# A change to a kernel

A Trainium2 kernel in raw Bass. Each change is traced through the code before it is run; then its result is given, and at the end why.

## The inputs

From the reference program:

~~~python
D_MODEL = 1024
BATCH = 1
SEQ = 256
DEPTH = 2
N_META = 16
BLK = 128
PAD = BLK - N_META
ROPE_THETA = 10000.0
EPS = 1e-6
NEG = -1e30
FOX_HEADS = 8
FOX_DH = 64
MLA_HEADS = 8
MLA_NOPE = 64
MLA_ROPE = 32
MLA_V = 64
MLA_QLORA = 384
MLA_KVLORA = 256
SWA_HEADS = 8
SWA_KV_HEADS = 2
SWA_DH = 64
WINDOW = 128
BRANCH_W = 512
N_BRANCH = 3
SPLIT_SIZES = (
    FOX_HEADS * FOX_DH, FOX_HEADS * FOX_DH, FOX_HEADS * FOX_DH, FOX_HEADS, BRANCH_W,
    MLA_QLORA, MLA_KVLORA, MLA_ROPE, BRANCH_W,
    SWA_HEADS * SWA_DH, SWA_KV_HEADS * SWA_DH, SWA_KV_HEADS * SWA_DH, BRANCH_W,
    N_BRANCH * D_MODEL,
)
N_IN = sum(SPLIT_SIZES)
MIX_W = D_MODEL // 4
N_BRANCH_2 = 4
CHUNK = 64
ROPE_BASE = 10000.0
CONV_K = 4
RET_HEADS = 4
RET_DK = MIX_W // RET_HEADS
RET_DV = MIX_W // RET_HEADS
SSD_HEADS = 4
SSD_P = MIX_W // SSD_HEADS
SSD_N = 128
SSD_GROUPS = 2
SSD_CONV_CH = MIX_W + 2 * SSD_GROUPS * SSD_N
GLA_HEADS = 4
GLA_DK = MIX_W // (2 * GLA_HEADS)
GLA_DV = MIX_W // GLA_HEADS
def setup_inputs(seed=0):
    out = dict(first_inputs(seed))
    for name, value in second_inputs(seed + 1).items():
        if name != "x":
            out[name + "_2"] = value
    return out
def setup_inputs(seed=0):
    import zlib
    import numpy as np
    out = dict(_drawn_inputs(seed))
    spreads = {}
    factors = {'norm_g': 3.106,
     'g_cq': 8.0,
     'g_ckv': 6.299,
     'sinks': 5.607,
     'ret_norm_g_2': 20.437,
     'ssd_conv_b_2': 3.099,
     'ssd_norm_g_2': 11.948,
     'gla_b_alpha_2': 3.5,
     'gla_norm_g_2': 21.0,
     'ml_conv_b_2': 7.532,
     'ml_b_i_2': 64.0,
     'ml_norm_g_2': 22.315,
     'final_norm_g_2': 7.742,
     'ffn_norm_g_2': 6.651}
    for name, (base, spread) in spreads.items():
        noise = np.random.default_rng([zlib.crc32(name.encode()), seed]).standard_normal(out[name].shape)
        drawn = base * np.exp(spread * noise) if base else spread * noise
        out[name] = jnp.asarray(drawn.astype(out[name].dtype))
    for name, factor in factors.items():
        out[name] = (out[name] * factor).astype(out[name].dtype)
    return out
~~~

## The kernel

This version passes the check below. Parts that the changes do not touch are left out, as marked.

~~~python
from contextlib import ExitStack
import numpy as np
import concourse.bass as bass
from concourse import mybir
F32 = mybir.dt.float32
F32R = mybir.dt.float32r
U32 = mybir.dt.uint32
ALU = mybir.AluOpType
ACT = mybir.ActivationFunctionType
AX = mybir.AxisListType
P = 128
D = 1024
KT = D // P
DEPTH = 2
META = 16
SEQ = 256
TA = META + SEQ
EPS = 1e-6
NEG = -1e30
THETA = 10000.0
SLOT = 2080
NSLOT = 4
NHIGH = 2
AHEAD = NHIGH * 2
TT = [(0, META), (META, P), (META + P, P)]
KEYS = [(0, P), (P, P), (2 * P, META)]
HEADS = 8
LV = [64, 32, 16, 8, 4, 2, 1]
FF = 2816
EXPERTS = 8
NF = FF // P
GROUP = 64
HEAVY = 2
ROOMS = [2 * GROUP if 0 < r <= HEAVY else GROUP for r in range(EXPERTS)]
TURN = [0, 3, 1, 4, 5, 2, 6, 7]
PASSES = max(-(-min(SEQ, 2 * SEQ // max(r, 1)) // n) for r, n in enumerate(ROOMS))
W2B = 384
PAIRS = 4
RAW = 3 * PAIRS
HI = 4
FIRST = RAW + HI
HALF = NF // 2
UPS = EXPERTS * HALF
TILES = 3 * UPS
def up_tile(g, half):
    return 2 * g + half if g < 2 else 4 + 3 * (g - 2) + half
def down_tile(d):
# ... lines 48 to 54 stand in the diff
    f = np.float32
    cols, parts = {}, []
    def put(name, a):
        full = np.zeros((P, a.shape[1]), f)
        full[:a.shape[0]] = a
        at = sum(x.shape[1] for x in parts)
        cols[name] = (at, a.shape[1])
        parts.append(full)
    def rotation(n, half, lo):
        r = np.zeros((n, n), f)
        for base in range(lo, n, 2 * half):
            for i in range(half):
                r[base + half + i, base + i] = -1.0
                r[base + i, base + half + i] = 1.0
        return r
    def angles(half, n):
        inv = f(THETA) ** (-np.arange(half, dtype=f) / f(half))
        return np.arange(n, dtype=f)[None, :] * inv.astype(f)[:, None]
    i = np.arange(P)
    put("ident", np.eye(P, dtype=f))
    put("ones", np.ones((P, P), f))
    put("rot64", rotation(P, 32, 0))
    a64 = np.tile(angles(32, TA), (4, 1))
    put("cos64", np.cos(a64))
    put("sin64", np.sin(a64))
    shared = sum(x.shape[1] for x in parts)
    put("rot32", rotation(P, 16, 0))
    a32 = np.tile(angles(16, TA), (8, 1))
    put("cos32", np.cos(a32))
    put("sin32", np.sin(a32))
    for name, window in (("causal", TA), ("band", P)):
        m = np.zeros((P, 0), f)
        for q0, nq in TT:
            rel = (q0 + i)[:, None] - np.arange(q0 + nq)[None, :]
            m = np.concatenate([m, np.where((rel >= 0) & (rel < window), 0, NEG).astype(f)], 1)
        put(name, m)
    first = sum(x.shape[1] for x in parts)
    put("blk64", np.kron(np.eye(2, dtype=f), np.ones((64, 64), f)))
    rel = np.arange(SEQ)[None, :] - i[:, None]
    put("segmask", np.where(rel >= 0, 0, NEG).astype(f))
    place = np.arange(1, GROUP + 1)
    put("iota", np.tile(np.concatenate([place, place]).astype(f), (P, 1)))
    put("slots", np.tile(np.arange(1, P + 1, dtype=f), (P, 1)))
    put("lead", np.tile(np.arange(8, 0, -1, dtype=f) + 8.0 * P * P * (np.arange(EXPERTS) == 0), (P, 1)))
    put("expert", np.tile(np.arange(EXPERTS, dtype=f), (P, 1)))
    put("room", np.tile(np.array(ROOMS, f), (P, 1)))
    put("first", np.tile(np.arange(8, 0, -1, dtype=f), (P, 1)))
    lg = np.log1p(-np.exp2(-5.0 - np.arange(4)))
    put("decay", np.concatenate([np.where(rel >= 0, np.exp(np.maximum(rel, 0) * g), 0) for g in lg], 1).astype(f))
    put("sel", np.kron(np.eye(4, dtype=f), np.ones((1, P), f)))
    put("selpair", np.kron(np.eye(4, dtype=f), np.ones((1, 64), f)))
    levels = [np.eye(P, dtype=f)]
    for s in LV:
        levels.append(((i[:, None] // (2 * s) == i[None, :] // (2 * s)) & (i[:, None] // s % 2 == 0)
                       & (i[None, :] // s % 2 == 1)).astype(f))
    put("levels", np.concatenate(levels, 1))
    return cols, np.concatenate(parts, 1), shared, first
def build(nc, a, consts, out, events):
    ccols, _, c_shared, c_first = constants()
    with ExitStack() as ctx:
        new = {}
        limit = nc.sbuf_bytes_remaining // 4 - 16
        n_low = (NSLOT + NHIGH) * SLOT + 2 * KT * TA
        with nc.sbuf_tensor("memr", [P, n_low], F32R) as memr:
            pass
        mem_low = ctx.enter_context(nc.sbuf_tensor("mem_low", [P, n_low], F32))
        at_ring = -(-(n_low + 2 * KT * TA + 2 * TA + 4 + c_shared + 80 + 8 * TA + 32) // 8) * 8
        first_block = max(c_first - c_shared + 36 * TA, 6144 + NF * SEQ)
        at_tail = -(-(at_ring + first_block + sum(n for _, n in ccols.values()) - c_first + 620) // 8) * 8
        at_squares = n_low + KT * TA
        with nc.sbuf_tensor("below_squares", [P, at_squares - n_low], F32):
            with nc.sbuf_tensor("memr_squares", [P, KT * TA], F32R) as memr_squares:
                pass
        with nc.sbuf_tensor("below_ring", [P, at_ring - n_low], F32):
            with nc.sbuf_tensor("memr_ring", [P, at_tail - at_ring], F32R) as memr_ring:
                pass
            with nc.sbuf_tensor("mem_ring", [P, at_tail - at_ring], F32) as mem_ring:
                pass
            with nc.sbuf_tensor("below_tail", [P, at_tail - at_ring], F32):
                with nc.sbuf_tensor("memr_tail", [P, limit - at_tail], F32R) as memr_tail:
# ... lines 135 to 145 left out
        def carve(*shape):
# ... lines 147 to 149 left out
            assert top[0] <= limit and (first >= n_low or top[0] <= n_low), (first, n, limit)
# ... lines 151 to 172 left out
        assert top[0] == n_low
        x = carve(KT, TA)
        at_sq = top[0]
        assert at_sq == at_squares
# ... lines 177 to 207 left out
        assert top[0] <= at_sq + KT * TA
# ... lines 209 to 220 left out
        assert top[0] <= after_z
# ... lines 222 to 225 left out
        assert (mark, upper) == (at_ring, at_tail)
# ... lines 227 to 251 left out
        assert top[0] <= at_conv
# ... lines 253 to 263 left out
        assert top[0] <= after_z
# ... lines 265 to 281 left out
        single, single_r = [], []
        for i in range(2, 5):
            single.append(mem_ring[:, 2048 * i:2048 * (i + 1)])
            single_r.append(carve_both(2048)[1])
        htok = [carve(D)]
        assert top[0] <= after_z
        top[0] = -(-(after_z + ccols["decay"][0] - c_first) // 8) * 8
        single.append(mem_ring[:, top[0] - at_ring:top[0] - at_ring + 2048])
        single_r.append(carve_both(2048)[1])
        assert top[0] <= after_z + c_all - c_first
        top[0] = 0
        assert len(pair_r) == len(single_r) == PAIRS
# ... lines 294 to 299 left out
        assert len(hi_r) == HI
# ... lines 301 to 308 left out
        assert top[0] <= ring_end
        top[0] = at_h + D
        he_l = high_places(KT, P)[1]
        assert top[0] <= at_hh
# ... lines 313 to 315 left out
        assert top[0] <= n_low
# ... lines 317 to 319 left out
        by_rank = rank_work[:, 6, 40:48].bitcast(mybir.dt.int32)
# ... lines 321 to 340 left out
        def at(name, *key):
            return family(name), events.get((name, *key), 1)
# ... lines 343 to 356 left out
        def full(eng, *name):
            n = unit[name]
            eng.wait_ge(*at(f"acc_full{n % 2}", *name))
# ... lines 360 to 368 left out
        class Steps:
            def __init__(self, eng, own):
                self.eng, self.own, self.last = eng, own, None
# ... lines 372 to 375 left out
            def settle(self):
                if self.last:
                    self.eng.wait_ge(*self.last)
        pcol, pcol2, param_dmas = {}, {}, []
        def pput(name, n):
            pcol[name] = sum(k for _, k in pcol.values()), n
            assert sum(pcol[name]) <= par.shape[1], pcol[name]
# ... lines 383 to 454 left out
        def scores2(pe, l, i):
# ... lines 456 to 458 left out
            elif l == 0:
# ... lines 460 to 579 left out
                pe.wait_ge(*at("pt_act", g - 2))
            c = first_row(g // 24)
            p, bank, side = sm[g % 2], TB[g % 2], XB[0:META, 2 * P * (g % 2):2 * P * (g % 2 + 1)]
            for q0, nq in TT:
                if not q0 and c:
                    continue
                ins = pe.transpose(bank[0:min(P, q0 + nq), q0:q0 + nq], p[0:nq, c:c + min(P, q0 + nq)],
                                   const("ident", nq)[:, 0:nq])
                if q0 == META:
                    ins = pe.transpose(side[:, 0:P], p[:, c + P:c + P + META], const("ident"))
                if q0 > META:
                    ins = pe.transpose(bank[:, TA:TA + P], p[:, c + P:c + 2 * P], const("ident"))
                    ins = pe.transpose(side[:, P:2 * P], p[:, c + 2 * P:c + TA], const("ident"))
                c += q0 + nq
            ins.then_inc(*sig("pt_full", g))
        def pv_pair(pe, g):
            kind, hd = g % 24 // 8, g % 8
            for i in (g, g + 1):
                pe.wait_ge(*at("pt_act", i))
                pe.wait_ge(*at("pt_dve", i))
            if g >= 2:
                pe.wait_ge(*at("y_ready", g // 2 - 1))
            lo = first_row(g // 24)
            for t, nk, q0, n in ((0, P, lo, TA - lo), (1, P, TA - P, P), (1, META, P - META, 32), (2, META, 2 * P - META, 32)):
                for i in range(2):
                    v, v0 = ((vf, 64 * (hd + i)), (vm, 64 * (hd + i)), (vw, 64 * (hd // 4)))[kind]
                    main, rest = ptm[(g + i) % 4], ptx[(g + i) % 4]
                    rhs = main[:, q0 if t == 0 else TA:][:, 0:n] if nk == P else rest[0:META, 32 * (t - 1):32 * t]
                    ins = pe.matmul(OB[64 * i:64 * i + 64, q0:q0 + n], v[0:nk, t, v0:v0 + 64], rhs,
                                    start=(t == 0), stop=(t == 2), skip_group_check=True)
            ins.then_inc(*sig("o_full", g // 2))
        def rope_tile(name):
            return 2 * (name[0] == "rk") + name[2]
        def first_row(l):
            return META if l == DEPTH - 1 else 0
        def branch_slots(n):
            return range(4 * (n % 2), 4 * (n % 2) + 4)
        def merged_slot(j):
            return (j + 4) % KT
        def turns(eng, body):
            n = eng.alloc_register("passes_left")
            eng.reg_mov(n, 1)
            def learn():
                eng.wait_ge(*at("passes_known"))
                eng.reg_mov(n, eng.value_load(passes[0:1, :], min_val=1, max_val=PASSES))
            with eng.Fori(0, n) as p:
                body(p, learn)
        def tile_done(p, n):
            return family("m_done"), p * (TILES + FIRST) + n + 1 + FIRST
        def gained(k):
            return (asc, tsc)[k // 4][:, k % 4, 0:T]
        token_root, token_scale, token_sum = route[:, 17, 8:10], route[:, 17, 10:12], route[:, 17, 12:14]
        flat_h = h.rearrange("p a b -> p (a b)")
        gain_row, square_out = flat_h[:, 0:D], [flat_h[:, D + i * T:D + (i + 1) * T] for i in range(4)]
        def heavy(i):
            return ROOMS[TURN[i]] > GROUP
        def parts(i):
            return 2 if heavy(i) else 1
        def heavy_before(i):
            return sum(heavy(k) for k in range(i))
        def pair_of(g):
            return g if g < PAIRS + HI // 2 else (g - PAIRS - HI // 2) % PAIRS
        def raw_tile(n, singles=single, pairs=pair, rest=(wide_hi[:, 0:4096], last_raw)):
            g, j = TILE_ORDER[n]
            if j == 2:
                return singles[g % PAIRS]
            k = pair_of(g)
            if k > PAIRS:
                return rest[1][j]
            return (rest[0] if k == PAIRS else pairs[k])[:, 2048 * j:2048 * (j + 1)]
        def raw_tile_r(n):
            return raw_tile(n, single_r, pair_r)
        def raw_loaded(p, n):
            g, j = TILE_ORDER[n]
            if j == 2:
                return family(f"m_down{g % PAIRS}"), 16 * (p * UPS // PAIRS + g // PAIRS + 1)
            k = pair_of(g)
            if k >= PAIRS:
                last = max(range(k - PAIRS, len(chunks), NSLOT))
                s, before = at(f"w_loaded{k - PAIRS}", last)
# ... lines 660 to 665 stand in the diff
            return TB[o % 2][:, o // 2 * T:o // 2 * T + T] if t else (*SB, XB, OB)[o][:, 0:T]
        def last_quarter(o):
            return (0, 2, 1, 3)[o]
        def moe_pe(pe, logit, open_group):
            def tokens(c):
                for t in range(2):
                    for k in range(4):
                        ins = pe.transpose(YB[2 * t + c][:, k * P:(k + 1) * P], gained(4 * c + k)[:, t * P:(t + 1) * P],
                                           const("ident"))
                    ins.then_inc(*sig("htok_full", t, c))
            tokens(0)
            logit(KT - 1)
            pe.wait_ge(*at("squares_added", ("ffn", 1), False))
            for t in range(2):
                ins = pe.matmul(XB[:, t:t + 1], sq[:, 0, t * P:(t + 1) * P], const("ones")[:, 0:1], start=True, stop=True)
            ins.then_inc(*sig("token_sums", 0))
            tokens(1)
            pe.wait_ge(*at("chosen"))
            pe.sem_inc(family("m_done"), HI)
            sel0, sel1, tri = route[:, 4, 0:8], route[:, 4, 8:16], act_e[:, 0, 0:P]
            bank = open_group(("place",))
            for i, (c, lhsT, rhs, last) in enumerate(((0, tri, sel0, True), (8, const("ones"), sel0, False), (8, tri, sel1, True),
                                                      (16, const("ones"), sel0, False), (16, const("ones"), sel1, True))):
                ins = pe.matmul(bank[:, c:c + 8], lhsT, rhs, start=(i == 0), stop=last, skip_group_check=True)
            ins.then_inc(*sig(f"acc_full{unit['place',] % 2}", "place"))
            pe.wait_ge(*evacuated("place"))
            def gather(p, i):
                n = parts(i) * GROUP
                pe.wait_ge(family("m_pall"), p * EXPERTS + i + 1)
                for j in range(KT):
                    if i == 0 and j % 4 == 0:
                        for t in range(2):
                            pe.wait_ge(*at("htok_high", t, j // 4))
                    for t in range(2):
                        ins = pe.matmul((XB, OB)[j // 4][:, j % 4 * n:(j % 4 + 1) * n], htok[t][:, j * P:(j + 1) * P],
                                        pall[i % 2][:, t, 0:n], start=(t == 0), stop=(t == 1))
                    if j % 4 == 3:
                        ins.then_inc(family("m_picked"), 1)
            def gates_in(p, i):
                if i == 0:
                    pe.wait_ge(*at("gates_known"))
                for t in range(2):
                    ins = pe.matmul(OB[:, 0:1], pall[i % 2][:, t, :], gate_rank[:, t, TURN[i]:TURN[i] + 1],
                                    start=(t == 0), stop=(t == 1))
                ins.then_inc(family("m_gates"), 1)
            def slot_turn(p, i):
                if i + 1 < EXPERTS:
                    pe.wait_ge(family("m_he"), p * 2 * EXPERTS + 2 * i + 4)
                else:
                    pe.wait_ge(family("m_added"), p * 4 * EXPERTS + 4 * i)
                for t in range(2):
                    ins = pe.transpose(XB[:, t * P:(t + 1) * P], pall[i % 2][:, t, :], const("ident"))
                ins.then_inc(family("m_gt_full"), 1)
            def up(p, g):
                i, c = divmod(g, HALF)
                if g >= 2:
                    pe.wait_ge(family("m_hidden"), p * UPS + g - 1)
                for half in range(2):
                    n = up_tile(g, half)
                    if c == 0:
                        pe.wait_ge(family("m_he"), p * 2 * EXPERTS + 2 * i + (half + 1 if heavy(i) else 2))
                    if heavy(i):
                        pe.wait_ge(*split_done(p, n))
                        high, low = hi_r[SPLIT.index(n) % HI], raw_tile_r(n)
                        for k in range(4):
                            kk = 4 * half + k
                            for j, (h_, w_) in enumerate(((he_h, high), (he_h, low), (he_l, high))):
                                ins = pe.matmul(ACC[g % 2][:, :], h_[:, kk, :], w_[:, 512 * k:512 * k + 512],
                                                start=(kk == 0 and j == 0), stop=(kk == KT - 1 and j == 2))
                    else:
                        pe.wait_ge(*raw_loaded(p, n))
                        for k in range(4):
                            kk = 4 * half + k
                            for f in range(2):
                                ins = pe.matmul(ACC[g % 2][64 * f:64 * f + 64, 0:2 * P], he[i % 2][:, kk, :],
                                                raw_tile(n)[:, 512 * k + 256 * f:512 * k + 256 * (f + 1)],
                                                start=(kk == 0), stop=(kk == KT - 1), skip_group_check=True)
                    ins.then_inc(family("m_done"), 1)
            def turn(p, g):
                pe.wait_ge(family("m_hidden"), p * UPS + g + 1)
                for f in range(parts(g // HALF)):
                    ins = pe.transpose(TB[g % 2][:, f * P:(f + 1) * P], act_e[:, g % 2, f * P:(f + 1) * P], const("ident"))
                ins.then_inc(family("m_turned"), 1)
            def down(p, d):
                i, c = divmod(d, HALF)
                n = down_tile(d)
                pe.wait_ge(family("m_act"), p * UPS + d + 1)
                if c == 0 and i:
                    pe.wait_ge(family("m_y"), p * EXPERTS + i)
                if heavy(i):
                    pe.wait_ge(*split_done(p, n))
                    pe.wait_ge(family("m_act_low"), p * HEAVY * HALF + heavy_before(i) * HALF + c + 1)
                    high, low = hi_r[SPLIT.index(n) % HI], raw_tile_r(n)
                    for f in range(2):
                        for half in range(2):
                            at_ = f * D + 512 * half
                            for j, (a_, w_) in enumerate(((act_h, high), (act_h, low), (act_l, high))):
                                ins = pe.matmul(SB[half][:, :], a_[:, d % 2, f * P:(f + 1) * P], w_[:, at_:at_ + 512],
                                                start=(c == 0 and f == 0 and j == 0),
                                                stop=(c == HALF - 1 and f == 1 and j == 2))
                else:
                    pe.wait_ge(*raw_loaded(p, n))
                    for f in range(2):
                        for half in range(2):
                            ins = pe.matmul(SB[0][64 * half:64 * half + 64, :], act_t[:, d % 2, GROUP * f:GROUP * (f + 1)],
                                            raw_tile(n)[:, f * D + 512 * half:f * D + 512 * half + 512],
                                            start=(c == 0 and f == 0), stop=(c == HALF - 1 and f == 1),
                                            skip_group_check=True)
                ins.then_inc(family("m_done"), 1)
            def scatter(p, i, q):
                last = i == EXPERTS - 1
                if q == 0:
                    if not last:
                        pe.wait_ge(family("m_slot_gate"), p * EXPERTS + i + 2)
                    pe.wait_ge(family("m_gt"), p * EXPERTS + i + 1)
                    pe.wait_ge(family("m_y"), p * EXPERTS + i + 1)
                elif not last:
                    pe.wait_ge(family("m_added"), p * 4 * EXPERTS + 4 * i + 2)
                for j in range(2):
                    for half in range(2):
                        bank, c = spread_bank(i, q, half)[:, j * T:(j + 1) * T], (2 * q + j) * P
                        if heavy(i):
                            ins = pe.matmul(bank, ye[:, half, c:c + P], gt[:, :], start=True, stop=True)
                        else:
                            ins = pe.matmul(bank, ye[64 * half:64 * half + 64, 0, c:c + P], gt[64 * half:64 * half + 64, :],
                                            start=True, stop=True, skip_group_check=True)
                ins.then_inc(family("m_scattered"), 1)
            def turn_out(p, o):
                r = last_quarter(o)
                pe.wait_ge(family("m_added"), p * 4 * EXPERTS + 4 * (EXPERTS - 1) + o + 1)
                if o >= 2:
                    pe.wait_ge(family("m_out_squares"), p * 8 + 2 * o - 2)
                for t in range(2):
                    for j in range(2):
                        ins = pe.transpose(out_part(t, o)[:, j * P:(j + 1) * P], x2[:, 2 * r + j, t * P:(t + 1) * P], const("ident"))
                    ins.then_inc(family("m_out_full"), 1)
            def body(p, learn):
                gather(p, 0)
                for g in range(UPS + 2):
                    i, c = divmod(g, HALF)
                    if g == 2 * HALF:
                        learn()
                    if g < UPS:
                        up(p, g)
                    if g == 0:
                        gates_in(p, 0)
                    if 1 <= g <= UPS:
                        turn(p, g - 1)
                    if g >= 2:
                        down(p, g - 2)
                    if 3 <= c < 5 and i:
                        scatter(p, i - 1, c - 3)
                    if c == 8 and i + 1 < EXPERTS:
                        if i:
                            pe.wait_ge(family("m_added"), p * 4 * EXPERTS + 4 * i)
                        gather(p, i + 1)
                    if c == 10:
                        slot_turn(p, i)
                        if i + 1 < EXPERTS:
                            gates_in(p, i + 1)
                for q in range(2):
                    scatter(p, EXPERTS - 1, q)
                for o in range(4):
                    turn_out(p, o)
                pe.wait_ge(family("m_out_sums"), p + 1)
                pe.wait_ge(family("m_out_gained"), p * 4 + 4)
                pe.sem_inc(family("m_done"), FIRST)
            turns(pe, body)
# ... lines 834 to 863 stand in the diff
                                .then_inc(raw_loaded(p, n)[0], 16)
                    else:
                        sp.dma_start(wide_hi[:, 0:4096] if k == PAIRS else pair[k], weights(expert, i, c, 0))\
                            .then_inc(raw_loaded(p, n)[0], 16)
                    if n == 2 * TILES // EXPERTS:
                        learn()
                        sp.dma_start(gain_row, a["final_norm_g_2"].rearrange("(r d) -> r d", r=1).broadcast_to((P, D)))\
                            .then_inc(family("m_gain_row"), 16)
            turns(sp, body)
        def moe_act(act):
            A, cp = nc.scalar.activation, nc.scalar.copy
            act.wait_ge(*at("token_sums", 0))
            A(token_root, XB[:, 0:2], ACT.Sqrt, bias=eps[:, 0:1], scale=1.0 / D).then_inc(*sig("token_root", 0))
            act.wait_ge(*at("token_scale", 0))
            for c in range(2):
                for t in range(2):
                    act.wait_ge(*at("htok_full", t, c))
                    A(htok[t][:, 512 * c:512 * c + 512], YB[2 * t + c][:, :], ACT.Identity, scale=token_scale[:, t:t + 1])\
                        .then_inc(*sig("htok_high", t, c))
            act.wait_ge(*at("top_diff"))
            A(route[:, 7, 0:2], route[:, 6, 0:2], ACT.Exp).then_inc(*sig("top_exp"))
            def high(p, n):
                at_ = SPLIT.index(n)
                act.wait_ge(*raw_loaded(p, n))
                act.wait_ge(*tile_done(p, SPLIT[at_ - HI] if at_ >= HI else FIRST - 1))
                cp(hi_r[at_ % HI], raw_tile(n)).then_inc(family("m_high"), 1)
            def expert_in(p, i):
                if heavy(i):
                    for j in range(2):
                        act.wait_ge(family("m_picked"), p * 2 * EXPERTS + 2 * i + j + 1)
                        cp(he_h[:, 4 * j:4 * j + 4, :], (XB, OB)[j][:, :].rearrange("p (k c) -> p k c", k=4))\
                            .then_inc(family("m_he_high"), 1)
                else:
                    act.wait_ge(family("m_picked"), p * 2 * EXPERTS + 2 * i + 1)
                    cp(he[i % 2][:, 0:4, :], XB[:, 0:4 * GROUP].rearrange("p (k c) -> p k c", k=4)).then_inc(family("m_he"), 1)
            def y_out(p, i):
                act.wait_ge(*tile_done(p, down_tile(HALF * i + HALF - 1)))
                for half in range(parts(i)):
# ... lines 902 to 907 stand in the diff
                        learn()
                    if s == 0:
                        expert_in(p, 0)
                    if s < UPS and heavy(i):
                        high(p, up_tile(s, 0))
                        high(p, up_tile(s, 1))
                    if 1 <= s <= UPS:
                        g, n = s - 1, parts((s - 1) // HALF)
                        act.wait_ge(*tile_done(p, up_tile(g, 1)))
# ... lines 917 to 922 stand in the diff
                        expert_in(p, i + 1)
                    if s >= 2:
                        n = parts((s - 2) // HALF)
                        act.wait_ge(family("m_turned"), p * UPS + s - 1)
                        cp((act_h if n == 2 else act_t)[:, s % 2, 0:n * P], TB[s % 2][:, 0:n * P]).then_inc(family("m_act"), 1)
                        if c == 0 and i:
                            act.wait_ge(family("m_gt_full"), p * EXPERTS + i)
                            cp(gt, XB[:, 0:T]).then_inc(family("m_gt"), 1)
                        if n == 2:
                            high(p, down_tile(s - 2))
                A(stat[0:1, 1, 14:15], eps[0:1, 0:1], ACT.Sqrt)
                y_out(p, EXPERTS - 1)
                for o in range(4):
                    for t in range(2):
                        if o >= 2:
                            act.wait_ge(family("m_out_squares"), p * 8 + 2 * o + t - 3)
                        act.wait_ge(family("m_out_full"), p * 8 + 2 * o + t + 1)
                        A(square_out[2 * (o % 2) + t], out_part(t, o), ACT.Square,
                          accum_out=route[:, 16, 4 * t + o:4 * t + o + 1]).then_inc(family("m_out_squares"), 1)
                act.wait_ge(family("m_out_sums"), p + 1)
            turns(act, body)
        def moe_dve(dve, st):
            V = nc.vector
            S3, TS, TTn = V.scalar_tensor_tensor, V.tensor_scalar, V.tensor_tensor
            def both(i):
                return route[:, i, :].rearrange("p (t e) -> p t e", t=2)
            lt, eq, oh1, oh2, sel, gate, pos = both(0), both(1), both(2), both(3), both(4), both(5), both(8)
            m1, m2, dd, fm = route[:, 9, 0:2], route[:, 10, 0:2], route[:, 6, 0:2], route[:, 11, 0:2]
            def wide(v):
                return v.unsqueeze(2).broadcast_to((P, 2, 8))
            dve.wait_ge(*at("logits"))
            st.settle()
            st(V.tensor_copy(lt, OB[:, 0:16].rearrange("p (t e) -> p t e", t=2)))
            def first_max(best, onehot):
                st.settle()
                st(V.tensor_reduce(best, lt, AX.X, ALU.max))
                st.settle()
                st(TTn(eq, lt, wide(best), ALU.is_equal))
                st.settle()
                for t in range(2):
                    st(TTn(eq[:, t, :], eq[:, t, :], const("first"), ALU.mult))
                st.settle()
                st(V.tensor_reduce(fm, eq, AX.X, ALU.max))
                st.settle()
                st(TTn(onehot, eq, wide(fm), ALU.is_equal))
                st.settle()
            first_max(m1, oh1)
            st(TS(act_e[:, 0, 0:P], const("segmask")[:, 0:P], 0.0, None, ALU.is_equal))
            dve.wait_ge(*at("token_root", 0))
            st(V.reciprocal(token_scale, token_root), sig("token_scale", 0))
            st(S3(out=lt, in0=oh1, scalar=NEG, in1=lt, op0=ALU.mult, op1=ALU.add))
            first_max(m2, oh2)
            st(TTn(sel, oh1, oh2, ALU.add), sig("chosen"))
            st(TTn(dd, m2, m1, ALU.subtract))
            st.settle()
            st(TTn(dd, dd, token_scale, ALU.mult), sig("top_diff"))
            def table(i):
                return rank_work[:, i, :].rearrange("p (a b) -> p a b", a=EXPERTS)
            def down_rows(v):
                return v.unsqueeze(2).broadcast_to((P, EXPERTS, EXPERTS))
            def along(v):
                return v.unsqueeze(1).broadcast_to((P, EXPERTS, EXPERTS))
            key, rank, tot, tot_rank, over, over2, by_rank_f = \
                (rank_work[:, 6, 8 * i:8 * i + 8] for i in (0, 1, 2, 3, 4, 6, 7))
            most, over3 = rank_work[:, 7, 32:38], rank_work[:, 7, 40:48]
            def place(p, i):
                if i >= 2:
                    dve.wait_ge(family("m_gt_full"), p * EXPERTS + i - 1)
                for t in range(2):
                    ins = TS(pall[i % 2][:, t, :], const("slots" if heavy(i) else "iota"),
                             pos_rank[:, t, TURN[i]:TURN[i] + 1], None, ALU.is_equal)
                ins.then_inc(family("m_pall"), 1)
            b = full(dve, "place")
            st(TTn(pos, sel, b[:, 0:16].rearrange("p (t e) -> p t e", t=2), ALU.mult))
            st(S3(out=key, in0=b[:, 16:24], scalar=8.0, in1=const("lead"), op0=ALU.mult, op1=ALU.add))
            st(V.tensor_copy(tot, b[:, 16:24]), free("place"))
            st.settle()
            for t in range(2):
                ins = TS(pall[0][:, t, :], const("iota"), pos[:, t, 0:1], None, ALU.is_equal)
            ins.then_inc(family("m_pall"), 1)
# ... lines 1003 to 1008 left out
            st(TTn(table(2), table(1), along(const("expert")), ALU.mult))
# ... lines 1010 to 1020 left out
            st(V.tensor_copy(by_rank, by_rank_f))
# ... lines 1022 to 1043 left out
            st(TTn(passes, most[:, 2:3], most[:, 5:6], ALU.add), sig("passes_known"))
# ... lines 1045 to 1047 left out
            assert PASSES == 4
            def low(p, n):
                at_ = SPLIT.index(n)
                dve.wait_ge(family("m_high"), p * len(SPLIT) + at_ + 1)
                TTn(raw_tile_r(n), raw_tile(n), hi_f[at_ % HI], ALU.subtract).then_inc(family("m_split"), 1)
# ... lines 1053 to 1078 left out
            def body(p, learn):
                for s in range(UPS + 2):
                    i, c = divmod(s, HALF)
                    if s == 2 * HALF:
# ... lines 1083 to 1085 left out
                    if s < UPS and heavy(i):
                        low(p, up_tile(s, 0))
                        low(p, up_tile(s, 1))
                    if c == 1 and s < UPS:
                        gates_out(p, i)
                    if 1 <= s <= UPS:
                        g, n = s - 1, parts((s - 1) // HALF)
                        dve.wait_ge(family("m_tanh"), p * UPS + g + 1)
# ... lines 1094 to 1097 left out
                        dve.wait_ge(family("m_silu"), p * UPS + g + 1)
                        S3(out=act_e[:, g % 2, 0:n * P].rearrange("p (a b) -> p a b", a=n),
                           in0=hid[2 + g % 2][:, 0:n * P].rearrange("p (a b) -> p a b", a=n),
                           scalar=slot_gate[:, g // HALF % 2:g // HALF % 2 + 1], in1=pair[:, :, P:2 * P],
                           op0=ALU.mult, op1=ALU.mult).then_inc(family("m_hidden"), 1)
                    if s >= 2 and heavy((s - 2) // HALF):
                        dve.wait_ge(family("m_act"), p * UPS + s - 1)
                        TTn(act_l[:, s % 2, :], TB[s % 2][:, 0:2 * P], act_f[:, s % 2, :], ALU.subtract)\
                            .then_inc(family("m_act_low"), 1)
                        low(p, down_tile(s - 2))
# ... lines 1108 to 1501 left out
        def _(sp):
            def ring_chunk(n):
                if n >= NSLOT:
                    sp.wait_ge(*at(*last_use[n - NSLOT]))
                for o, k, c, src in chunks[n]:
                    sp.dma_start(wring[n % NSLOT][:, o:o + k * c].rearrange("p (k c) -> p k c", k=k), src)\
                        .then_inc(*sig(f"w_loaded{n % NSLOT}", n, by=16))
            def mlp_step(c):
                f0, nf = STEPS[c]
                if c >= 3:
                    sp.wait_ge(*at("down_done", sum(STEPS[c - 3]) - 1))
                lo, hi = f0 * P, (f0 + nf) * P
                for m, w in enumerate((a["ffn_w1_2"], a["ffn_w3_2"])):
                    sp.dma_start(mring[c % 3][:, 2048 * m:2048 * m + KT * nf * P].rearrange("p (k c) -> p k c", k=KT),
                                 w[0][:, lo:hi].rearrange("(k p) c -> p k c", p=P)).then_inc(*sig(f"mlp_w13_{c % 3}", c, by=16))
                sp.dma_start(mring[c % 3][:, 4096:4096 + nf * D].rearrange("p (k c) -> p k c", k=nf),
# ... lines 1518 to 1520 left out
            sp.dma_start(cs[:, 0:P], consts[:, 0:P]).then_inc(*sig("tables", by=16))
            sp.dma_start(xs[0:META, 0:D], a["meta_tokens"]).then_inc(*sig("x_loaded", 0, by=16))
            for t in range(2):
                sp.dma_start(xs[:, (t + 1) * D:(t + 2) * D], a["x"][0, t * P:(t + 1) * P, :])\
# ... lines 1525 to 1527 left out
            for n in range(mid):
                if n == 1:
                    sp.dma_start(cs[:, P:c_shared], consts[:, P:c_shared]).then_inc(*sig("tables_rest", by=16))
                if n == params2_from[0]:
                    sp.wait_ge(*at("o_full", 12 * DEPTH - 1))
                    sp.wait_ge(*at("y_ready", 12 * DEPTH - 1))
                ring_chunk(n)
                if n >= params2_from[0]:
                    for dst, src in later[:6]:
                        sp.dma_start(dst, src, allow_slow_non_contiguous=True)\
                            .then_inc(*sig("mix_gains" if len(later) == len(param_dmas) - n1 else "params2", by=16))
                        later = later[1:]
            assert not later
            sp.wait_ge(*at("mix_done", 0))
            for c in range(12):
                if c == 2:
                    sp.wait_ge(*at("up1", 1))
                    for i in range(2):
                        sp.wait_ge(*at("raw_moved", i))
                mlp_step(c)
            for n in range(mid, len(chunks)):
                if n < mid + 2:
                    sp.wait_ge(*at("up1", NF - 2 + n - mid))
                ring_chunk(n)
            moe_sync(sp)
            for i in range(2):
                sp.wait_ge(*at("act_scaled", i))
                sp.dma_start(out[0, 0:P, 512 * i:512 * i + 512], ytok[:, 0, 512 * i:512 * i + 512])\
                    .then_inc(*sig("out_stored", by=16))
                sp.wait_ge(*at("dve_scaled", i))
                sp.dma_start(out[0, P:2 * P, 512 * i:512 * i + 512], ytok[:, 1, 512 * i:512 * i + 512])\
                    .then_inc(*sig("out_stored", by=16))
            sp.wait_ge(*at("out_stored"))
# ... lines 1561 to 2064 left out
        def _(dve):
# ... lines 2066 to 2396 left out
            def pair_done(l, pair):
# ... lines 2398 to 2403 left out
                elif m == 1:
# ... lines 2405 to 2727 left out
def kernel(**inputs):
# ... lines 2729 to 2733 left out
    moe = np.empty((EXPERTS, HALF, 3 * P * 2048), np.float32)
    ups, downs = moe[..., 0:P * 4096].reshape(EXPERTS, HALF, P, 2, 4, 2, 2, P), moe[..., P * 4096:]
    for m, w in enumerate((w1, w3)):
        ups[..., m, :] = w.reshape(EXPERTS, 2, 4, P, HALF, 2, P).transpose(0, 4, 3, 1, 2, 5, 6)
    downs[:] = w2.reshape(EXPERTS, HALF, 2, P, D).transpose(0, 1, 3, 2, 4).reshape(EXPERTS, HALF, P * 2 * D)
    arrays["moe"] = moe
# ... lines 2740 to 2751 left out
~~~

## The check

Each version is built for the chip and then run in the instruction-level simulator with its race detector on. The run must end, and the outputs must be finite and agree with the reference within bounds. A version can fail by a data race, a semaphore race, a deadlock, NaN or inf, wrong values, a read of memory that it has not written, or a refusal by the build. The simulator fills memory that was never written with NaN and refuses most reads of bytes that still belong to an earlier tile.

## Change 1, to the kernel above

~~~diff
--- before.py
+++ after.py
@@ -48,7 +48,7 @@
     return 3 * d + 6 if d < UPS - 2 else TILES - UPS + d
 TILE_ORDER = {up_tile(g, half): (g, half) for g in range(UPS) for half in range(2)}
 TILE_ORDER.update({down_tile(g): (g, 2) for g in range(UPS)})
-LOAD_ORDER = [n for n in range(TILES) if TILE_ORDER[n][1] != 1]
+LOAD_ORDER = [n for n in range(TILES) if TILE_ORDER[n][1] == 0 or TILE_ORDER[n][1] == 2 and TILE_ORDER[n][0] < PAIRS]
 LOAD_ORDER.sort(key=lambda n: (FIRST if PAIRS <= TILE_ORDER[n][0] < PAIRS + HI // 2 and TILE_ORDER[n][1] == 0 else n, n))
 SPLIT = [n for n in range(TILES) if ROOMS[TURN[TILE_ORDER[n][0] // HALF]] > GROUP]
 def constants():
@@ -660,6 +660,16 @@
                 return s, before + 16 * (k - PAIRS + 1) * (p + 1)
             of_place = [q for q in range(UPS) if pair_of(q) == k]
             return family(f"m_up{k}"), 16 * (p * len(of_place) + of_place.index(g) + 1)
+        def weights(expert, i, c, j):
+            lo, f = (0, 4096) if j < 2 else (P * 4096, 2048)
+            if i == 0:
+                return a["moe"][0, c, lo:lo + P * f].rearrange("(p f) -> p f", f=f)
+            return a["moe"][bass.DynSlice(expert[i], 1), c, lo:lo + P * f].rearrange("o (p f) -> (o p) f", f=f)
+        def expert_of(eng, i):
+            r = TURN[i]
+            if i == 1:
+                eng.wait_ge(*at("passes_known"))
+            return eng.value_load(by_rank[0:1, r:r + 1], min_val=0, max_val=EXPERTS - 1)
         def split_done(p, n):
             return family("m_split"), p * len(SPLIT) + SPLIT.index(n) + 1
         def out_part(t, o):
@@ -834,30 +844,20 @@
         def spread_bank(i, q, half):
             return ACC[half] if i == EXPERTS - 1 and q else (XB, OB)[half]
         def moe_sync(sp):
-            def weights(expert, i, c, j):
-                lo, f = (0, 4096) if j < 2 else (P * 4096, 2048)
-                if i == 0:
-                    return a["moe"][0, c, lo:lo + P * f].rearrange("(p f) -> p f", f=f)
-                return a["moe"][bass.DynSlice(expert[i], 1), c, lo:lo + P * f].rearrange("o (p f) -> (o p) f", f=f)
             def body(p, learn):
                 expert = {0: 0}
                 for n in LOAD_ORDER:
                     g, j = TILE_ORDER[n]
                     i, c = divmod(g, HALF)
                     if i not in expert:
-                        r = TURN[i]
-                        if i == 1:
-                            sp.wait_ge(*at("passes_known"))
-                        expert[i] = sp.value_load(by_rank[0:1, r:r + 1], min_val=0, max_val=EXPERTS - 1)
+                        expert[i] = expert_of(sp, i)
                     k = pair_of(g)
-                    if j == 2 and g >= PAIRS:
-                        sp.wait_ge(*tile_done(p, down_tile(g - PAIRS)))
-                    elif j < 2 and g >= PAIRS + HI // 2:
+                    if j < 2 and g >= PAIRS + HI // 2:
                         sp.wait_ge(*tile_done(p, up_tile(max(q for q in range(g) if pair_of(q) == k), 1)))
                     else:
                         sp.wait_ge(family("m_done"), p * (TILES + FIRST) + (FIRST if j < 2 and k >= PAIRS else RAW))
                     if j == 2:
-                        sp.dma_start(single[g % PAIRS], weights(expert, i, c, 2)).then_inc(raw_loaded(p, n)[0], 16)
+                        sp.dma_start(single[g], weights(expert, i, c, 2)).then_inc(raw_loaded(p, n)[0], 16)
                     elif k > PAIRS:
                         for half in range(2):
                             sp.dma_start(last_raw[half], weights(expert, i, c, 0)[:, 2048 * half:2048 * (half + 1)])\
@@ -902,6 +902,7 @@
                     ins = cp(ye[:, half, :], SB[half][:, :])
                 ins.then_inc(family("m_y"), 1)
             def body(p, learn):
+                expert = {0: 0}
                 for s in range(UPS + 2):
                     i, c = divmod(s, HALF)
                     if s == 2 * HALF:
@@ -917,6 +918,11 @@
                         A(hid[g % 2][:, 0:n * P].rearrange("p (a b) -> p a b", a=n),
                           ACC[g % 2][:, 0:2 * n * P].rearrange("p (a b) -> p a b", a=n)[:, :, 0:P], ACT.Tanh, scale=0.5)\
                             .then_inc(family("m_tanh"), 1)
+                    if PAIRS <= s < UPS:
+                        if i not in expert:
+                            expert[i] = expert_of(act, i)
+                        assert up_tile(s - 1, 1) > down_tile(s - PAIRS)
+                        act.dma_start(single[s % PAIRS], weights(expert, i, c, 2)).then_inc(raw_loaded(p, down_tile(s))[0], 16)
                     if c == 2 and i:
                         y_out(p, i - 1)
                     if c == 9 and i + 1 < EXPERTS:
~~~

### Trace

1. The hunks, in order.
 - `LOAD_ORDER` keeps tiles with `j == 0`, and tiles with `j == 2` only where `g < PAIRS`.
 - `weights` moves out of `moe_sync` unchanged, and `expert_of(eng, i)` is new: a wait on `passes_known` for `i == 1`, then a `value_load` from `by_rank`.
 - `moe_sync` calls `expert_of(sp, i)`, drops the wait `tile_done(p, down_tile(g - PAIRS))`, and loads `single[g]`.
 - The act body gets `expert = {0: 0}`.
 - The act body issues `single[s % PAIRS]` loads for `PAIRS <= s < UPS`, incrementing `m_down{s % 4}`.

2. Constants. `NF = 2816 // 128 = 22`, `HALF = 11`, `UPS = 88`, `TILES = 264`. `up_tile(g, half)` is `2g + half` for g below 2 and `3g - 2 + half` after; `down_tile(d)` is `3d + 6` for d < 86, then 262 and 263. PE issues up(0) as 0,1; up(1) as 2,3; up(2) as 4,5; down(0) as 6; up(3) as 7,8; down(1) as 9. The tile number is the PE order.

3. Is a `single` slot free when act overwrites it? At step s act has executed `act.wait_ge(*tile_done(p, up_tile(g, 1)))` with g = s - 1.
 - First trip, s = 4: up_tile(3,1) = 8, and the slot's last user is down_tile(0) = 6.
 - Middle, s = 30: up_tile(29,1) = 86 against down_tile(26) = 84.
 - Last, s = 87: up_tile(86,1) = 257 against down_tile(83) = 255.

 `m_done` is incremented on the matmuls, and the Trainium skill's TensorE page states that matmuls start and complete in program order. So the earlier down tile is finished. For heavy experts the ScalarE copy and the VectorE subtraction on that slot precede the PE reads through `split_done`. The slot is free; the assert also holds (3s - 4 > 3s - 6).

4. Does every down tile arrive in time? Act issues down(s) in step s, and PE uses it in iteration s + 2. Act's own `high(p, down_tile(s - 2))` waits at step s for a load issued two steps earlier. Tiles 0 to 3 come from sp. No cycle appears in this path.

5. Can the shared semaphore `m_down{k}` be met by the wrong increment? The target is `16 * (p * 22 + g // 4 + 1)`. For k = 0, sp's load of g = 0 makes 16 and act's load of g = 4 makes 32. Act issues the latter only after PE's down(0), which follows PE's wait for 16. In a next pass, sp would wait for `p * (TILES + FIRST) + RAW`, which at p = 1 is 264 + 16 + 12 = 292. Before PE's closing `pe.sem_inc(family("m_done"), FIRST)` the count is 280, so sp comes after all of the pass's uses. One load is in flight per semaphore; this closes.

6. Is `by_rank` legal and written for act? `expert_of(act, 1)` runs at s = 11, since `divmod(11, 11) = (1, 0)`, and waits for `passes_known`. The VectorE writes `by_rank` before the signalling `passes` instruction, with lines between left out. For i = 2 and later, act has already passed that wait. Expert 0 uses the static branch in `weights`. The register value in `DynSlice` is act's own, not sp's. A DMA issued from ScalarE is HWDGE, and the source and destination dtype declarations are those of the moved loads. No fault here.

7. What else hung on the tiles removed from sp's loop? Within `for n in LOAD_ORDER` stands
 `if n == 2 * TILES // EXPERTS:`
 followed by `learn()` and
 `sp.dma_start(gain_row, a["final_norm_g_2"]...)` with `.then_inc(family("m_gain_row"), 16)`.
 The trigger is n = 2 * 264 // 8 = 66. Is 66 still an element of the list?
 - As an up tile: `3g - 2 + half = 66` needs 3g = 68 (half 0) or 67 (half 1); neither has an integer g.
 - As a down tile: `3d + 6 = 66` gives d = 20. So `TILE_ORDER[66] = (20, 2)`.

 The old filter `TILE_ORDER[n][1] != 1` kept it. The new filter needs `20 < PAIRS = 4`, which is false. Only down tiles 6, 9, 12 and 15 remain, plus the up tiles with half 0: 0, 2, then 4, 7, ... , that is 3g - 2, never a multiple of 3 beyond the first 0. The condition is therefore false on every trip. It is plain Python evaluated while sp's program is generated, so the whole block is never emitted.

8. Does the sort or another line put 66 back? `LOAD_ORDER.sort(...)` changes only the order. The act body tests `if s == 2 * HALF` (22) for its own `learn`, and contains no `gain_row` load. Act's load of down(20) at s = 20 brings only the weights.

9. Consequence for `gain_row`. It is `flat_h[:, 0:D]`, the final norm's gain, 1024 columns on 128 partitions. In the printed code the only DMA into it under that name, and the only increment of `m_gain_row`, is the one lost. The final stage must use it: PE ends its body with `pe.wait_ge(family("m_out_gained"), p * 4 + 4)`, whose producers apply the gain. The line that waits on `m_gain_row` is left out. A semaphore whose sole increment accompanies this load likely serves a wait for it, and that wait would need 16 while the count stays 0. Then `m_out_gained` cannot reach 4, PE stops at its wait, and sp in turn stops at `sp.wait_ge(*at("act_scaled", 0))` or its VectorE counterpart. This happens on every schedule.

10. Consequence for `learn`. sp's `passes_left` register is set by `eng.reg_mov(n, 1)` and never replaced from `passes`. If the routing needs two or more passes, the other engines repeat their bodies while sp leaves after one, and the raw tiles of the second pass never load: also a hang. With one pass this second effect is harmless. The data's pass count cannot be formed here, so the first consequence carries the verdict.

11. Weighing. The slot reuse, semaphore targets, expert register and load timing close. The certain fault is the orphaned trigger n = 66: moving down(20) off sp deletes the gain load and its signal along with sp's pass count. Were the consumer without a wait, it would not hang there, but a dedicated semaphore speaks for a wait. The forecast is that the run stops in the final norm, with the consumer of `m_gain_row` waiting for ever.

Verdict before the run: it deadlocks (chance of passing: 3 in 100).

### Result

The version deadlocked.

~~~text
DeadlockException: Deadlock detected!
simulate(): machine quiescent with 10 timeline(s) still parked — deadlock:
  The program has branches, so an instruction said to be still to come may never run.
  Core 0: DVE is stuck at I-27350 (TensorTensor, kernel.py:1083): m_gain_row (Sem252) is 0 and must be >= 16. Nothing found on this core adds to it.
  Core 0: PL is stuck at I-27380 (EventSemaphore, just after kernel.py:1587): barrier_Pool_Activation_PE_DVE_SP_gather (Sem96) is 0 and must be >= 4. ACT I-27371 (Drain, just after kernel.py:2069) would add 1, but comes 6 instructions after I-22276, where ACT is stuck; 3 more instructions would add to it.
  Core 0: ACT is stuck at I-22276 (RegisterAlu, just before kernel.py:2065): m_out_sums (Sem183) is 0 and must be >= 1. DVE I-27358 (TensorReduce, kernel.py:1131) would add 1, but comes 4 instructions after I-27350, where DVE is stuck.
  Core 0: SP is stuck at I-17474 (DMACopy, kernel.py:1561): act_scaled (Sem194) is 0 and must be >= 1. ACT I-22280 (Activation, kernel.py:2069) would add 1, but comes 3 instructions after I-22276, where ACT is stuck; 1 more in
~~~

## Trying a fix

Step 7 found this fault. The message has DVE at I-27350 with m_gain_row at 0, needing 16, and nothing that adds to it. ACT's m_out_sums and SP's act_scaled only follow. The gain load and `learn()` need a trigger tile that the new LOAD_ORDER still holds.

~~~diff
--- before.py
+++ after.py
@@ -866,5 +866,5 @@
                         sp.dma_start(wide_hi[:, 0:4096] if k == PAIRS else pair[k], weights(expert, i, c, 0))\
                             .then_inc(raw_loaded(p, n)[0], 16)
-                    if n == 2 * TILES // EXPERTS:
+                    if n == up_tile(2 * HALF + 1, 0):
                         learn()
                         sp.dma_start(gain_row, a["final_norm_g_2"].rearrange("(r d) -> r d", r=1).broadcast_to((P, D)))\
~~~

Tile 67, up_tile(23, 0), stays in LOAD_ORDER and occurs once, so the block is emitted. Its load waits for tile 56, while the old trigger waited for tile 54, so the write to gain_row starts no earlier relative to PE. Slots and counts stay unchanged, and the run had already reached the final norm. What remains is a fault after it, or a race that the deadlock hid. Chance of passing: 91 in 100.

The patched version passed the check.

The run confirms that the gain load and its signal are emitted again and that no race follows; the patched version was not run on a chip. The patch cures the fault, since sp again sends the data that the wait needs. It gives up no part of the change; the gain load only comes behind tile 67's load instead of 66's. The run does not show whether a second pass, which needs the restored `learn()`, was taken.

## Why change 1 failed

The rule comes from the code: a wait needs an increment that is emitted. The old filter `TILE_ORDER[n][1] != 1` protected these lines, since it kept all down tiles and with them the number that the Python test names. A chip would hang too; the Trainium skill's page on debugging hangs names unsatisfiable semaphore waits as a cause.

The trace in hindsight. The forecast was right, and step 7 decided it. Step 9 is false in one place: "PE stops at its wait", where the wait meant is that for `m_out_gained`. PE first executes `pe.wait_ge(family("m_out_sums"), p + 1)`, whose increment comes behind the stuck DVE instruction, so PE stops at that earlier wait. Its inference that a left-out line waits for `m_gain_row` was a guess, and the result confirms it. Step 6 rests partly on left-out lines between `by_rank` and `passes`. Step 10's second hang was not isolated by a run; the patched version restores `learn()` in the same block.

To carry over. When a change moves some iterations of a loop to another engine, check every side action in that loop keyed to one index value, and confirm that the value is still in the list.
